# A change to a kernel

A Trainium2 kernel in raw Bass. Each change is traced through the code before it is run; then its result is given, and at the end why.

## The inputs

From the reference program:

~~~python
D_MODEL = 1024
BATCH = 1
SEQ = 256
DEPTH = 2
CHUNK = 64
N_EVEN = (DEPTH + 1) // 2
N_ODD = DEPTH // 2
EPS = 1e-6
ADA_SCALE = 0.5
MIX_WIDTH = D_MODEL
POOL_WIDTH = MIX_WIDTH // 2
POOL_WINDOWS = (2, 4, 8, 16)
N_POOL = len(POOL_WINDOWS)
POOL_GROUP = POOL_WIDTH // N_POOL
S5_WIDTH = MIX_WIDTH - POOL_WIDTH
S5_GROUP = 16
S5_GROUPS = S5_WIDTH // S5_GROUP
S5_STATE = 64
S5_DT_MIN = 1e-3
S5_DT_MAX = 1e-1
M2_INNER = 2 * D_MODEL
M2_HEADDIM = 64
M2_HEADS = M2_INNER // M2_HEADDIM
M2_GROUPS = 8
M2_HPG = M2_HEADS // M2_GROUPS
M2_STATE = 128
M2_CONV = 4
M2_BC = M2_GROUPS * M2_STATE
M2_CONV_DIM = M2_INNER + 2 * M2_BC
M2_PROJ = M2_INNER + M2_CONV_DIM + M2_HEADS
M2_DT_MIN = 1e-3
M2_DT_MAX = 1e-1
FFN_HIDDEN = 2816
N_EXPERTS = 8
TOP_K = 2
EXPERT_HIDDEN = 3584
kernel_name = "hybrid_pool_s5_ssd_moe_streaming_trunk"
~~~

The reference program's inputs, by name, type and shape:

~~~text
x: float32 [1, 256, 1024]
c: float32 [1, 1024]
ada_w: float32 [2, 1024, 6144]
ada_b: float32 [2, 6144]
norm_g: float32 [2, 4, 1024]
mix_w_in: float32 [1, 1024, 1024]
pool_w: float32 [1, 4, 128, 128]
pool_scale: float32 [1, 512]
s5_lam_re: float32 [1, 32, 64]
s5_lam_im: float32 [1, 32, 64]
s5_log_step: float32 [1, 32]
s5_b_re: float32 [1, 32, 64, 16]
s5_b_im: float32 [1, 32, 64, 16]
s5_c_re: float32 [1, 32, 16, 64]
s5_c_im: float32 [1, 32, 16, 64]
s5_d: float32 [1, 512]
s5_w_glu: float32 [1, 512, 512]
mix_w_out: float32 [1, 1024, 1024]
ffn_w_gate: float32 [1, 1024, 2816]
ffn_w_up: float32 [1, 1024, 2816]
ffn_w_down: float32 [1, 2816, 1024]
m2_w_in: float32 [1, 1024, 6176]
m2_conv_w: float32 [1, 4, 4096]
m2_conv_b: float32 [1, 4096]
m2_dt_bias: float32 [1, 32]
m2_a_log: float32 [1, 32]
m2_d: float32 [1, 32]
m2_norm_g: float32 [1, 2048]
m2_w_out: float32 [1, 2048, 1024]
moe_w_router: float32 [1, 1024, 8]
moe_b_router: float32 [1, 8]
moe_w_gate: float32 [1, 8, 1024, 3584]
moe_w_up: float32 [1, 8, 1024, 3584]
moe_w_down: float32 [1, 8, 3584, 1024]
~~~

## The kernel

This version passes the check below. Parts that the changes do not touch are left out, as marked.

~~~python
from contextlib import ExitStack
import concourse.bass as bass
from concourse import mybir
ALU = mybir.AluOpType
ACT = mybir.ActivationFunctionType
AX = mybir.AxisListType
F32 = mybir.dt.float32
I32 = mybir.dt.int32
P = 128
D = 1024
KC = D // P
TOK = 256
NB = TOK // P
EPS = 1e-6
HALF = 512
NADA = 6 * D // HALF
POOL_WINDOWS = (2, 4, 8, 16)
NQ = 16
# ... lines 19 to 26 left out
TILE = 4096
S5_SLOTS = 4
L1_SLOTS = 6
ROUND = 12582912.0
TWO_PI = 6.283185
# ... lines 32 to 38 stand in the diff
        tiles.append((kind, n, slot))
    head = [("ada0", n) for n in range(4)] + [("mixin", 1), ("mixin", 0)]
    head += [("ada0", n) for n in range(4, NADA)] + [("glu", 0), ("mixout", 0), ("mixout", 1)]
    for n, (kind, i) in enumerate(head):
        put(kind, i, n % S5_SLOTS)
# ... lines 44 to 52 left out
    for n, (kind, i) in enumerate(ffn):
        put(kind, i, (n + 4) % RING)
    l1 = [("xbc", n) for n in range(8)] + [("z", n) for n in range(4)] + [("m2out", n) for n in range(4)]
    for n, (kind, i) in enumerate(l1):
# ... lines 57 to 60 left out
AT = {(kind, n): i for i, (kind, n, _) in enumerate(TILES)}
# ... lines 62 to 65 left out
LAST_SLOT6 = max(i for i, t in enumerate(TILES) if t[2] == 6)
# ... lines 67 to 69 left out
for _i, (_k, _n, _s) in enumerate(TILES):
# ... lines 71 to 89 left out
def hybrid_trunk(nc, a, out):
    with ExitStack() as ctx:
# ... lines 92 to 95 left out
        ps = [ctx.enter_context(nc.psum_tensor(f"bank{i}", [P, HALF], F32)) for i in range(8)]
        ring = sb("ring", [P, RING, TILE])
        x = sb("x", [P, NB, D])
        ident = sb("ident", [P, P])
        tri_after = sb("tri_after", [P, 2, P])
        tri, after = tri_after[:, 0], tri_after[:, 1]
        ones = sb("ones", [P, P])
        slot_iota = sb("slot_iota", [P, P])
        earlier = sb("earlier", [P, NE, NE])
        cols = sb("cols", [P, 3, P])
        mod = sb("mod", [P, 2, 6, KC])
        mod_flat = mod[:, :, :, :].rearrange("p l v k -> p (l v k)")
# ... lines 108 to 125 left out
        def area(at, *shape):
            n = 1
            for s in shape:
                n *= s
            assert at + n <= ARENA, (at, n)
            v = arena[:, at:at + n]
            if len(shape) == 1:
                return v
            names = "abcd"[:len(shape)]
            return v.rearrange(f"p ({' '.join(names)}) -> p {' '.join(names)}",
                               **{k: s for k, s in zip(names, shape)})
        def slot(s, *shape):
            n = 1
            for k in shape:
                n *= k
            names = "abcd"[:len(shape)]
            return ring[:, s, 0:n].rearrange(f"p ({' '.join(names)}) -> p {' '.join(names)}",
                                             **{k: v for k, v in zip(names, shape)})
# ... lines 144 to 153 left out
        def bank(i, *shape):
            n = 1
            for k in shape:
                n *= k
            names = "abcd"[:len(shape)]
            return ps[i][:, 0:n].rearrange(f"p ({' '.join(names)}) -> p {' '.join(names)}",
                                           **{k: v for k, v in zip(names, shape)})
        lam_re, lam_im = cols[:, 0, 96:112], cols[:, 0, 112:128]
        C_PSCALE, C_S5D, C_M2G, C_CONVB, C_C = 64, 68, 72, 88, 120
        def norm_col(layer, i):
# ... lines 164 to 177 stand in the diff
        ys = area(12288, 4, TOK)
        b_raw, bb = area(10240, 2, NQ, 16), area(10752, 2, NQ, 16)
        c_raw = area(12288, 2, 4, P)
        grow = area(13312, D)
        modparts = area(13312, HALF), area(18944, HALF)
# ... lines 183 to 195 stand in the diff
        STEP, LRSTEP, MAG, LR, TAU, PA, FR, FI, PB, PC, INV, SIN1 = range(12)
        prm = hd[:, 0:3].rearrange("p a b c -> p (a b c)").rearrange("p (r q) -> p r q", q=NQ)
        log_step = prm[:, FR:FI + 1].rearrange("p a q -> p (a q)")
        act_f = area(2048, 2, 4, TOK)
# ... lines 200 to 202 left out
        bc = slot(6, 2, NG, TOK)
# ... lines 204 to 222 left out
        slots_flat = cols[:, 2, 0:(2 * NE + 1) * NB * 3]
        slots_of = cols[:, 2, 0:2 * NE * NB * 3].rearrange("p (q e b i) -> p q e b i", q=2, e=NE, b=NB)
        slots = cols[:, 2, 102:108].rearrange("p (b i) -> p b i", b=NB)
# ... lines 226 to 241 left out
        names = """small_in x_dec_in step_dec_in s5_in c_in pw_dec_in l1_in consts t_iota rows_turned cols_ready cT_zero c_ready
            ada_copied ada_turned ada_summed mod_ready inv_ready band_ready
            step_exp step_ready mag_ready inv_tail turn_ready turn_sin tab_ready tab_sin bx_zero bx_ready b_turned bt_ready c_turned ct_zero ct_ready
            xn_ready turned hT_low hT_high gs_ready u_mm u_ready pool_mm pool_in_ready pool_out_mm pool_out
            bu_mm z_ready neg_ready q_ready y_mm yskip ys_ready glu_mm glu_sig yT_ready gg_ready grow_mm grow_ready
# ... lines 247 to 261 left out
            def inc(self, ins, name):
                ins.then_inc(s[name], 1)
                self.n[name] = self.n.get(name, 0) + 1
# ... lines 265 to 312 left out
        def _(sp):
            def part(w, n, total):
# ... lines 315 to 318 left out
            sources = {
                "ada0": lambda n: part(a["ada_w"][0], n, 6 * D), "ada1": lambda n: part(a["ada_w"][1], n, 6 * D),
                "mixin": lambda n: part(a["mix_w_in"][0], n, D), "mixout": lambda n: part(a["mix_w_out"][0], n, D),
                "glu": lambda n: (w_cols(a["s5_w_glu"][0], 0, HALF), 4, HALF),
                "gate": lambda n: part(a["ffn_w_gate"][0], n, FFN), "up": lambda n: part(a["ffn_w_up"][0], n, FFN),
# ... lines 324 to 330 left out
            def small(dst, src):
                sp.dma_start(dst, src).then_inc(s["small_in"], 16)
# ... lines 333 to 342 left out
            for i, (kind, n, sl) in enumerate(TILES):
                src, k, w = sources[kind](n)
                if LAST_USER[i] is not None:
                    sp.wait_ge(s["tile_used"], LAST_USER[i] + 1)
                elif sl == 3:
                    sp.wait_ge(s["rows_turned"], 1)
                elif sl in (4, 5):
# ... lines 350 to 356 stand in the diff
                        for h in range(2):
                            sp.dma_start(c_raw[:, j, :, 64 * h:64 * h + 64],
                                         a[c_name][0].rearrange("(m g) h n -> (g h) m n", m=4)).then_inc(s["c_in"], 16)
                    sp.dma_start(pw, a["pool_w"][0].rearrange("g p n -> p g n")).then_inc(s["pw_dec_in"], 16)
                if (kind, n) == ("ada0", NADA - 1):
                    sp.dma_start(dtw[:, :, :], w_cols(a["m2_w_in"][0], INNER + 4096, HEADS)).then_inc(s["l1_in"], 16)
                    sp.dma_start(rw[:, :, :], w_cols(a["moe_w_router"][0], 0, NE)).then_inc(s["l1_in"], 16)
                    at = 0
                    for b_name, wide in (("m2_dt_bias", HEADS), ("m2_a_log", HEADS), ("m2_d", HEADS), ("moe_b_router", NE)):
                        sp.dma_start(bro[:, at:at + wide], a[b_name].broadcast_to([P, wide])).then_inc(s["l1_in"], 16)
# ... lines 367 to 371 left out
            def load_expert(one, ready, place):
                for what, t, m in ORDER:
                    for h in range(m):
# ... lines 375 to 377 left out
                        if what == "d":
                            dst = piece(at, 1, 2 * D) if m == 4 else piece(at, 2, D)
                            src = wd_pairs[one, :, t * 4 + h:t * 4 + h + 1, :] if m == 4 \
                                else wd[one, :, t * 8 + 2 * h:t * 8 + 2 * h + 2, :]
                        elif m == 4:
                            dst = piece(at, 2, D)
                            src = (wg if what == "g" else wu)[one, :, 2 * h:2 * h + 2, t * D:(t + 1) * D]
                        else:
                            dst = piece(at, 4, HALF)
                            src = (wg if what == "g" else wu)[one, :, 4 * h:4 * h + 4, t * D:t * D + HALF]
                        sp.dma_start(dst, src.rearrange("e p k n -> p (e k) n")).then_inc(piece_full[at], 16)
            def first_pass_ready(n):
                if n < PIECES0:
                    sp.wait_ge(s["tile_used"], MOE0 + n // 2 - RING + 1)
                elif n < PIECES:
                    sp.wait_ge(s["x_ready"], 6)
                else:
                    sp.wait_ge(s["tile_used"], MOE0 + n - PIECES + 1)
            for e in range(NE):
                load_expert(slice(e, e + 1), lambda j: first_pass_ready(e * ITEM + j),
                            lambda j: (e * ITEM + j) % PIECES)
            sp.wait_ge(s["cnt_ready"], 1)
            with sp.register("sp_items") as items:
                sp.reg_mov(items, NE)
                over = sp.value_load(cnt[0:1, 16:17])
                with sp.If(over > 0):
                    sp.wait_ge(s["tile_used"], MOE0 + NE * ITEM)
                    with sp.Fori(0, NE) as e:
                        n = sp.value_load(cnt[0:1, bass.ds(e + NE, 1)])
                        with sp.If(n > 0):
                            k = sp.snap(items)
                            load_expert(bass.ds(e, 1),
                                        lambda j: sp.wait_ge(s["tile_used"], k * ITEM + (MOE0 + j - PIECES0 + 1)),
                                        lambda j: j % PIECES0)
                            sp.reg_add(items, items, 1)
            for b in range(NB):
                sp.wait_ge(s["final"], b + 1)
                sp.dma_start(out[0, b * P:(b + 1) * P, :], x[:, b, :]).then_inc(s["stored"], 16)
            sp.wait_ge(s["stored"], 16 * NB)
        @block.gpsimd
        def _(pool):
            c = Counted(pool)
            g = nc.gpsimd
            for dst, v, op, pattern, cm in (
                    (ident[:, :], 0.0, ALU.not_equal, [[-1, P]], 1), (tri[:, :], 1.0, ALU.is_ge, [[1, P]], -1),
                    (after[:, :], 1.0, ALU.is_gt, [[-1, P]], 1),
                    (earlier[:, :, :], 1.0, ALU.is_gt, [[1, NE], [-1, NE]], 0)):
                c.then(g.memset(dst, v), "consts")
                c.inc(g.affine_select(out=dst, in_=dst, compare_op=op, fill=1.0 if op == ALU.not_equal else 0.0,
# ... lines 427 to 433 left out
            for i, win in enumerate(POOL_WINDOWS):
                c.inc(g.memset(inv_cnt[:, i, 16:TOK], 1.0 / win), "inv_tail")
            c.inc(g.memset(ct, 0.0), "ct_zero")
            c.inc(g.memset(bx, 0.0), "bx_zero")
            for i, win in enumerate(POOL_WINDOWS):
                b = band[:, i]
# ... lines 440 to 447 left out
            for b in range(NB):
                v = band[:, :, b, b * P:(b + 1) * P]
                c.then(g.tensor_tensor(v, v, ident[:, :].unsqueeze(1).broadcast_to([P, 4, P]), ALU.subtract), "band_ready")
            pool.wait_ge(s["tab_sin"], 2)
            for q in range(NQ):
# ... lines 453 to 464 stand in the diff
            pool.wait_ge(s["l1_in"], 96)
            for n in range(NB * NG):
                blk, grp = n // NG, n % NG
                if n >= 2:
                    pool.wait_ge(s["y_ready"], n - 1)
                src = xs[:, blk, TOK * grp:TOK * grp + TOK].rearrange("p (j c) -> p j c", j=4)
                for dst, v in ((xdt, hd[:, DT, blk, 4 * grp:4 * grp + 4]),
                               (xd, bro[:, 2 * HEADS + 4 * grp:2 * HEADS + 4 * grp + 4])):
                    c.inc(g.tensor_tensor(dst[:, n % 2].rearrange("p (j c) -> p j c", j=4), src,
# ... lines 474 to 489 left out
        def _(act):
            c = Counted(act)
            f = nc.scalar.activation
            def load(dst, src, name):
                act.dma_start(dst, src).then_inc(s[name], 16)
            load(x[:, :, :], a["x"][0].rearrange("(b p) d -> p b d", p=P), "x_dec_in")
            load(log_step, a["s5_log_step"].broadcast_to([P, 2 * NQ]), "step_dec_in")
            for i, n in enumerate(("s5_b_re", "s5_b_im")):
                load(b_raw[:, i], a[n][0].rearrange("(q g) n h -> (g n) q h", g=2), "s5_in")
            def ada(i):
# ... lines 500 to 502 left out
                c.inc(f(modparts[i // NADA], ps[6][:, :], ACT.Copy), "ada_copied")
# ... lines 504 to 509 left out
            def y_squares(n, base=0, prescale=None):
                f(sqrt_table[:, n - 1:n], eps[:, 0:1], ACT.Sqrt)
                for k, i in enumerate(OUT_ORDER[n - 1]):
# ... lines 513 to 521 left out
            def hT_high(n, n_mod, shift, dst=hT):
                act.wait_ge(s["turned"], n)
                act.wait_ge(s["gs_ready"], n)
                act.wait_ge(s["mod_ready"], n_mod)
                for kc in range(KC // 2, KC):
                    c.inc(f(dst[:, kc], bank(kc // 2, 2, TOK)[:, kc % 2], ACT.Identity, bias=shift[:, kc:kc + 1],
                            scale=gs[:, kc:kc + 1]), "hT_high")
            def grow_rows(n, dst, base=4):
                act.wait_ge(s["grow_mm"], n)
                for h in range(2):
                    c.inc(f(dst[:, HALF * h:HALF * h + HALF], ps[base + h][:, :], ACT.Copy), "grow_ready")
# ... lines 533 to 536 left out
            c.inc(f(cT[:, :, 0], cols[:, 1, C_C:C_C + KC], ACT.Silu), "c_ready")
            act.wait_ge(s["step_dec_in"], 16)
            for h in range(2):
                rows_h = slice(64 * h, 64 * h + 64)
                c.inc(f(prm[rows_h, STEP], log_step[rows_h, h:2 * NQ:2], ACT.Exp), "step_exp")
            act.wait_ge(s["step_ready"], 1)
            c.inc(f(prm[:, MAG], prm[:, LRSTEP], ACT.Exp), "mag_ready")
            ada(0)
            act.wait_ge(s["turn_ready"], 1)
            for row in (SIN1, PB):
# ... lines 547 to 560 stand in the diff
                qs = slice(half * NQ // 2, (half + 1) * NQ // 2)
                for k in range(2):
                    if k:
                        c.inc(f(tables[:, 1, qs], tables[:, 1, qs], ACT.Sin, bias=quarter_turn[:, 0:1], scale=-TWO_PI), "tab_sin")
                    else:
                        c.inc(f(tables[:, 0, qs], tables[:, 0, qs], ACT.Sin, scale=TWO_PI), "tab_sin")
# ... lines 567 to 574 stand in the diff
            act.wait_ge(s["ct_zero"], 1)
            for h in range(2):
                for j in range(4):
# ... lines 578 to 592 stand in the diff
                c.inc(f(ys[:, m], ys[:, m], ACT.Gelu_apprx_tanh), "ys_ready")
            def negate(q):
                act.wait_ge(s["z_ready"], 2 * q + 1)
                if q >= 2:
                    act.wait_ge(s["q_ready"], 2 * (q - 1))
                c.inc(f(zz[q % 2][:, 2], zz[q % 2][:, 0], ACT.Copy, scale=-1.0), "neg_ready")
# ... lines 599 to 612 stand in the diff
                    gelu((q - 6) // 4)
            negate(NQ - 1)
            gelu(3)
            for m in range(4):
                act.wait_ge(s["glu_mm"], m + 1)
                c.inc(f(uT[:, m], ps[m][:, 0:TOK], ACT.Sigmoid), "glu_sig")
            act.wait_ge(s["ada_turned"], NADA)
            grow_rows(1, grow)
            act.wait_ge(s["q_ready"], 2 * NQ)
# ... lines 622 to 626 left out
            hT_high(2, 2, mod[:, 0, 3])
# ... lines 628 to 639 left out
            hT_high(3, 3, mod[:, 1, 0])
# ... lines 641 to 645 left out
            def xs_copy(m):
                act.wait_ge(s["xs_turned"], 2 * m + 2)
                c.inc(f(xs[:, :, 2 * P * m:2 * P * (m + 1)], bank(4 + m % 2, NB, 2 * P), ACT.Copy), "xs_ready")
# ... lines 649 to 654 left out
            for n in range(32):
                act.wait_ge(s["conv_done"], n + 1)
                if n < 16:
                    if n >= 2:
                        act.wait_ge(s["xs_turned"], n - 1)
                    dst = xsT[:, n % 2]
                else:
                    if n == 16:
                        act.wait_ge(s["tile_used"], LAST_SLOT6 + 1)
                    dst = bc[:, n // 8 - 2, n % 8]
                c.inc(f(dst, conv[:, n % 2], ACT.Silu), "silu_done")
                if n == 4:
                    act.wait_ge(s["cs_mm"], 1)
                    act.wait_ge(s["ada_turned"], turn_of(2 * NADA - 1) + 1)
                    c.then(f(csrow, ps[6][0:NB * HEADS, 2 * P:3 * P], ACT.Copy), "act_step")
# ... lines 670 to 673 left out
                if n in (21, 25):
                    h = (n - 21) // 4
                    act.wait_ge(s["b_turned1"], 4 * h + 4)
                    c.inc(f(btok[:, 4 * h:4 * h + 4], bank(4 + h, 4, P), ACT.Copy), "btok_ready")
# ... lines 678 to 744 left out
        def _(dve):
            c = Counted(dve)
            v = nc.vector
            tt, ts, stt = v.tensor_tensor, v.tensor_scalar, v.scalar_tensor_tensor
# ... lines 749 to 774 left out
            def scale_cols(n, n_mod, scale, g):
                dve.wait_ge(s["mod_ready"], n_mod)
                if n > 1:
                    dve.wait_ge(s["hT_high"], 4 * (n - 1))
                c.then(stt(gs[:, :], scale, 1.0, g, ALU.add, ALU.mult), "gs_ready")
            def hT_low(n, shift, dst=hT):
                dve.wait_ge(s["turned"], n)
                for kc in range(KC // 2):
                    c.inc(ts(dst[:, kc], bank(kc // 2, 2, TOK)[:, kc % 2], gs[:, kc:kc + 1], shift[:, kc:kc + 1],
                             ALU.mult, ALU.add), "hT_low")
            def gate_cols(n, gate, g):
                dve.wait_ge(s["mod_ready"], c.n["mod_ready"])
# ... lines 787 to 789 left out
            def residual(n, n_sq, n_root, rows_, base=0, prescaled=False):
                def finish(b):
                    col = slice(2 + b, 3 + b)
# ... lines 793 to 797 left out
                    c.inc(stt(x[:, b], tmp[:, b], rst[:, col], x[:, b], ALU.mult, ALU.add), "x_ready")
                dve.wait_ge(s["grow_ready"], 2 * n)
                for k, i in enumerate(OUT_ORDER[n - 1]):
# ... lines 801 to 805 left out
                    at = slice(HALF * (i % 2), HALF * (i % 2) + HALF)
# ... lines 807 to 818 left out
            c.then(v.tensor_copy(cols[:, :, :], bank(0, 3, P)), "cols_ready")
            c.then(ts(prm[:, LR], lam_re, -1e-4, None, ALU.min), step)
            dve.wait_ge(s["t_iota"], 1)
            for i, win in enumerate(POOL_WINDOWS):
# ... lines 823 to 834 left out
            c.inc(stt(prm[:, PB], prm[:, TAU], 0.25, prm[:, PB], ALU.add, ALU.subtract), "turn_ready")
# ... lines 836 to 844 left out
            for dst, p1, p2, op in ((FR, PA, PB, ALU.add), (FI, PB, PA, ALU.subtract)):
                c.then(tt(prm[:, dst], prm[:, p1], prm[:, LR], ALU.mult), step)
                c.then(tt(prm[:, PC], prm[:, p2], lam_im, ALU.mult), step)
                c.then(tt(prm[:, dst], prm[:, dst], prm[:, PC], op), step)
                c.then(tt(prm[:, dst], prm[:, dst], prm[:, INV], ALU.mult), step)
            dve.wait_ge(s["s5_in"], 32)
            fr = prm[:, FR].unsqueeze(2).broadcast_to([P, NQ, 16])
            fi = prm[:, FI].unsqueeze(2).broadcast_to([P, NQ, 16])
            for dst, other, op in ((0, 1, ALU.subtract), (1, 0, ALU.add)):
                c.then(tt(bb[:, dst], b_raw[:, dst], fr, ALU.mult), step)
                c.then(tt(bb_tmp, b_raw[:, other], fi, ALU.mult), step)
                c.then(tt(bb[:, dst], bb[:, dst], bb_tmp, op), step)
            dve.wait_ge(s["bx_zero"], 1)
# ... lines 858 to 864 stand in the diff
                tS, tC = tables[:, 0, qs], tables[:, 1, qs]
                for q in range(quarter * NQ // 4, (quarter + 1) * NQ // 4):
                    c.inc(ts(tables[:, 0, q], t_row, prm[:, TAU, q:q + 1], None, ALU.mult), step)
                dve.wait_ge(s[step], c.n[step])
                c.then(ts(tC, tS, ROUND, -ROUND, ALU.add, ALU.add), step)
                c.then(tt(tS, tS, tC, ALU.subtract), step)
                c.inc(stt(tC, tS, -1.0, tS, ALU.mult, ALU.max), "tab_ready" if quarter % 2 else step)
            table_turns(0)
            mods(0, 4)
            scale_cols(1, 1, mod[:, 0, 1], norm_col(0, 0))
            hT_low(1, mod[:, 0, 0])
            table_turns(1)
# ... lines 877 to 893 stand in the diff
                c.then(tt(bu[:, 1], t[:, 0], bu[:, 1], ALU.subtract), step)
                if q >= 2:
                    dve.wait_ge(s["q_ready"], 2 * (q - 1))
                for k in range(2):
                    c.inc(v.tensor_tensor_scan(zz[q % 2][:, k], prm[:, MAG, q:q + 1].broadcast_to([P, TOK]), bu[:, k],
                                               0.0, ALU.mult, ALU.add), "z_ready")
                if q in (6, 10, 14):
                    skip((q - 6) // 4)
                dve.wait_ge(s["z_ready"], 2 * (q + 1))
            skip(3)
            mods(4, NADA)
            gate_cols(1, mod[:, 0, 2], norm_col(0, 1))
            gate_cols(2, mod[:, 0, 5], norm_col(0, 3))
            for m in range(4):
                dve.wait_ge(s["glu_sig"], m + 1)
                c.inc(tt(yT[:, 4 + m], ys[:, m], uT[:, m], ALU.mult), "yT_ready")
            residual(1, 6, 1, grow)
            norm_x(2)
            scale_cols(2, 2, mod[:, 0, 4], norm_col(0, 2))
            hT_low(2, mod[:, 0, 3])
# ... lines 914 to 925 left out
            gate_cols(3, mod[:, 1, 2], norm_col(1, 1))
            residual(2, 12, 3, grow)
            norm_x(3)
            scale_cols(3, 3, mod[:, 1, 1], norm_col(1, 0))
            hT_low(3, mod[:, 1, 0])
# ... lines 931 to 934 left out
            c.then(tt(hd[:, DA], bank(6, NB, HEADS), dt_bias, ALU.add), step)
            c.inc(stt(hd[:, TMP0], hd[:, DA], -1.0, hd[:, DA], ALU.mult, ALU.min), "dt_pre")
# ... lines 937 to 941 left out
            c.then(stt(hd[:, DA], hd[:, DT], -1.0, hd[:, TMP1, 0:1].broadcast_to([P, NB, HEADS]), ALU.mult, ALU.mult),
                   "da_ready")
            for n in range(32):
# ... lines 945 to 948 left out
                def tap(k):
                    return cols[:, 2, 32 * k + n:32 * k + n + 1]
                c.then(ts(y, p[:, 0:TOK], tap(3), cols[:, 1, C_CONVB + n:C_CONVB + n + 1], ALU.mult, ALU.add), step)
                for k in (2, 1):
                    c.then(stt(y[:, 3 - k:TOK], p[:, 0:TOK - 3 + k], tap(k), y[:, 3 - k:TOK], ALU.mult, ALU.add), step)
                c.inc(stt(y[:, 3:TOK], p[:, 0:TOK - 3], tap(0), y[:, 3:TOK], ALU.mult, ALU.add), "conv_done")
            scale_cols(4, MODS1, mod[:, 1, 4], norm_col(1, 2))
            dve.wait_ge(s["consts"], 2)
            c.inc(v.tensor_reduce(pick[:, :], ident.rearrange("p (j r) -> p r j", j=4)[:, 0:NE, :], AX.X, ALU.add), "rwg_ready")
# ... lines 958 to 1146 left out
            for b in range(NB):
                c.inc(stt(x[:, b], tmp2[:, b], rst[:, 2 + b:3 + b], x[:, b], ALU.mult, ALU.add), "final")
        @block.tensor
        def _(pe):
            mm, turn = nc.tensor.matmul, nc.tensor.transpose
# ... lines 1152 to 1154 left out
            def chain(out_, pairs, **kw):
                for i, (l, r) in enumerate(pairs):
                    ins = mm(out_, l, r, start=i == 0, stop=i == len(pairs) - 1, **kw)
                return ins
            def stay_warm(n, bk):
                for _ in range(n):
                    mm(ps[bk][:, 0:P], ident[:, :], ident[:, :], start=True, stop=True)
            def first_chain(out_, pairs, n):
                for i, kc in enumerate((0, 4, 1, 5, 2, 6, 3, 7)):
                    pe.wait_ge(s["hT_high" if kc >= 4 else "hT_low"], 4 * (n - 1) + kc % 4 + 1)
                    l, r = pairs[kc]
                    ins = mm(out_, l, r, start=i == 0, stop=i == KC - 1)
                return ins
            def ada_mm(i):
                if i:
                    pe.wait_ge(s["ada_copied"], turn_of(i))
                w = slot(arrived(ADA[i]), KC, HALF)
                for half in range(2):
                    for j in range(4):
                        kc = 2 * j + half
                        ins = mm(ps[6][32 * j:32 * j + 32, :], cT[:, kc, :], w[:, kc, :], start=half == 0, stop=half == 1)
                ins.then_inc(s["tile_used"], 1)
            def ada_turn(i):
                pe.wait_ge(s["ada_copied"], turn_of(i) + 1)
                if i in (NADA, 2 * NADA - 2):
                    pe.wait_ge(s["mod_ready"], 2 if i == NADA else 3)
                for k in range(4):
                    at = 4 * i + k
                    ins = mm(ps[7][:, at:at + 1], modparts[i // NADA][:, P * k:P * k + P], ones[:, 0:1], start=True, stop=True)
                ins.then_inc(s["ada_turned"], 1)
            def turn_x(n):
                for b in range(NB):
                    pe.wait_ge(s["xn_ready"], 2 * (n - 1) + b + 1)
                    for kc in range(KC):
                        ins = turn(ps[kc // 2][:, TOK * (kc % 2) + P * b:TOK * (kc % 2) + P * b + P],
                                   (xn if n > 1 else xn0)[:, b, P * kc:P * kc + P], ident[:, :])
                ins.then_inc(s["turned"], 1)
            def row_products(col, base):
                for kc in range(KC):
                    ins = mm(ps[base + kc // 4][:, P * (kc % 4):P * (kc % 4) + P], col[:, kc:kc + 1].broadcast_to([P, P]),
                             ident[:, :], start=True, stop=True)
# ... lines 1196 to 1199 left out
            for i in range(3):
                ins = turn(ps[0][:, P * i:P * i + P], rows[:, i, :], ident[:, :])
            ins.then_inc(s["rows_turned"], 1)
            stay_warm(WARM_C, 5)
# ... lines 1204 to 1217 stand in the diff
                ada_turn(i)
                if i == 0:
                    pe.wait_ge(s["cols_ready"], 1)
                    turn_x(1)
# ... lines 1222 to 1241 stand in the diff
            for i in range(2):
                for m in range(4):
                    ins = turn(ps[i][:, P * m:P * m + P], c_raw[:, i, m], ident[:, :])
            ins.then_inc(s["c_turned"], 1)
            pe.wait_ge(s["u_ready"], 2)
            def mixin_pool(b):
# ... lines 1248 to 1254 stand in the diff
            def pool_windows(i):
                if i == 0:
# ... lines 1257 to 1306 stand in the diff
            w = slot(arrived(AT["glu", 0]), 4, HALF)
            for m in range(4):
                chain(ps[m][:, 0:TOK], [(w[:, k, P * m:P * m + P], ys[:, k]) for k in range(4)]).then_inc(s["glu_mm"], 1)
            pe.wait_ge(s["gg_ready"], 1)
# ... lines 1311 to 1315 left out
            for h in range(2):
                i = AT["mixout", h]
                w = slot(arrived(i), KC, HALF)
                if h == 0:
                    pe.sem_inc(s["tile_used"], 1)
                for b in range(NB):
                    chain(ps[2 * b + h][:, :], [(yT[:, kc, P * b:P * b + P], w[:, kc]) for kc in range(KC)])\
# ... lines 1323 to 1334 left out
            def ada_columns(n):
                pe.wait_ge(s["ada_summed"], n - 1)
                for k in range(4):
                    at = 4 * (NADA + n) + k
                    ins = mm(ps[7][:, at:at + 1], modsum[:, n % 2, P * k:P * k + P], ones[:, 0:1], start=True, stop=True)
                ins.then_inc(s["tile_used"], 1)
            def ffn_down(t):
                n = 2 if t == 5 else 4
                w = slot(arrived(AT["down", t]), n, D)
                pe.wait_ge(s["f_act"], 4 * t + n)
                for i in range(4):
                    b, h = i // 2, i % 2
                    for j in range(n):
                        ins = mm(ps[i][:, :], act_f[:, t % 2, j, P * b:P * b + P], w[:, j, HALF * h:HALF * h + HALF],
# ... lines 1349 to 1356 left out
            for t in range(6):
                n_f = 2 if t == 5 else 4
                g, u = AT["gate", t], AT["up", t]
                wg = slot(arrived(g), KC, P * n_f)
                wu = slot(arrived(u), KC, P * n_f)
                for j in range(n_f):
                    n = 4 * t + j
                    for k, w in enumerate((wg, wu)):
                        if n:
                            pe.wait_ge(s["f_act" if k else "f_silu"], n)
                        pairs = [(w[:, kc, P * j:P * j + P], hT[:, kc]) for kc in range(KC)]
                        ins = chain(ps[4 + k][:, 0:TOK], pairs) if n or k else first_chain(ps[4][:, 0:TOK], pairs, 2)
# ... lines 1369 to 1437 left out
            pe.wait_ge(s["mod_ready"], MODS1)
# ... lines 1439 to 1535 left out
            for i, kc in enumerate((0, 4, 1, 5, 2, 6, 3, 7)):
                j = i % 4
                pe.wait_ge(s["hT_high" if kc >= 4 else "hT_low"], 12 + kc % 4 + 1)
# ... lines 1539 to 1548 left out
            chain(ps[1][:, 2 * NE:3 * NE], [(ones[:, :], sel[:, 0]), (ones[:, :], sel[:, 1])]).then_inc(s["pos_mm"], 1)
# ... lines 1550 to 1569 left out
            def expert(first_pass, g, k, nb, m, added, after_gate, after_turns):
# ... lines 1571 to 1594 left out
                def turn_hidden(t):
# ... lines 1596 to 1599 left out
                    for b, w in enumerate(bank_columns(nb, m, WIDTHS[t])):
                        for i in range(w // P):
                            if t < 3:
                                at = 2 * P * (i // 2) + i % 2
                                part = sg[:, b, at:at + 2 * P - 1:2]
                            else:
                                part = sg[:, b, P * i:P * i + P]
# ... lines 1607 to 1719 left out
~~~

## The check

Each version is built for the chip and then run in the instruction-level simulator with its race detector on. The run must end, and the outputs must be finite and agree with the reference within bounds. A version can fail by a data race, a semaphore race, a deadlock, NaN or inf, wrong values, a read of memory that it has not written, or a refusal by the build. The simulator fills memory that was never written with NaN and refuses most reads of bytes that still belong to an earlier tile.

## Change 1, to the kernel above

~~~diff
--- before.py
+++ after.py
@@ -32,7 +32,7 @@
 INV_TWO_PI = 0.15915494309189535
 WIDTHS = (512, 512, 512, 256)
 ITEM = 42
-ADA_AT = {4: 4, 5: 5, 7: 6, 8: 7, 10: 8, 11: 9, 13: 10, 14: 11}
+ADA_AT = {4: 4, 6: 5, 8: 6, 9: 7, 11: 8, 12: 9, 14: 10, 15: 11}
 def plan():
     tiles = []
     def put(kind, n, slot):
@@ -164,14 +164,14 @@
             at = (layer * 4 + i) * KC
             return cols[:, 1, at:at + KC]
         tables = ring[:, 4:6, :].rearrange("p k (q t) -> p k q t", q=NQ)
-        bt = slot(6, NQ, 2, P)
+        bt = slot(6, 4, 2, P)
         rows = slot(3, 3, P)
         t_row = s5_tmp[:, :]
         inv_cnt = area(11264, 4, TOK)
         xn0 = area(0, NB, D)
         hT = area(0, KC, TOK)
         yT = area(0, KC, TOK)
-        ct = area(2048, NQ, 2, P)
+        ct = area(2048, NQ, 2, 32)
         band = area(8192, 4, NB, TOK)
         u_tok = area(10240, NB, HALF)
         uT = area(11264, 4, TOK)
@@ -183,13 +183,14 @@
         modsum = area(8192, 2, HALF)
         temps = area(14336, 2, 2, TOK)
         zz = area(7424, 3, TOK), area(16384, 3, TOK)
-        qq = area(17408, 2, 2, 2, TOK)
+        qq = tuple(area(at, 2, 2, TOK) for at in (17408, 18432, 3072, 4096))
+        STEP_BANKS = (2, 3, 1)
         xn = area(14336, NB, D)
         junk_sq = area(16384, 4, HALF)
         sqrt_table = sb("sqrt_table", [P, 4])
         OUT_ORDER = ((0, 2, 1, 3), (0, 1, 2, 3), (0, 1, 2, 3))
         tmp = area(14336, NB, D)
-        bx = area(14336, 2, NQ, P)
+        bx = area(14336, 2, 4, P)
         pw = area(6144, 4, P)
         pool_in = area(6656, 2, TOK)
         bb_tmp = area(7168, NQ, 16)
@@ -350,7 +351,7 @@
                     sp.wait_ge(s["q_ready"], 2 * NQ)
                     sp.wait_ge(s["z_ready"], 2 * NQ)
                 elif sl == 6:
-                    sp.wait_ge(s["bu_mm"], NQ)
+                    sp.wait_ge(s["bu_mm"], NQ // 2)
                 sp.dma_start(slot(sl, k, w), src).then_inc(ring_full[sl], 16)
                 if (kind, n) == ("mixin", 0):
                     for j, c_name in enumerate(("s5_c_re", "s5_c_im")):
@@ -453,12 +454,12 @@
                 if q == NQ // 2:
                     pool.wait_ge(s["tab_sin"], 4)
                 pool.wait_ge(s["z_ready"], 2 * (q + 1))
-                if q >= 2:
-                    pool.wait_ge(s["y_mm"], q - 1)
+                if q >= 4:
+                    pool.wait_ge(s["y_mm"], q // 2 - 1)
                 for k in range(2):
                     if k:
                         pool.wait_ge(s["neg_ready"], q + 1)
-                    c.inc(g.tensor_tensor(qq[:, q % 2, k], zz[q % 2][:, k:k + 2],
+                    c.inc(g.tensor_tensor(qq[q % 4][:, k], zz[q % 2][:, k:k + 2],
                                           tables[:, 1 - k, q:q + 1, :].broadcast_to([P, 2, TOK]), ALU.mult), "q_ready")
             pool.wait_ge(s["xs_ready"], 8)
             pool.wait_ge(s["da_ready"], 1)
@@ -547,14 +548,12 @@
                 c.inc(f(prm[:, row], prm[:, row], ACT.Sin, scale=TWO_PI), "turn_sin")
             def bt_copy(i):
                 act.wait_ge(s["b_turned"], i + 1)
-                c.inc(f(bt[:, 2 * i:2 * i + 2], bank((4 if i < 2 else 6) + i % 2, 2, 2, P), ACT.Copy), "bt_ready")
+                c.inc(f(bt[:, 2 * i:2 * i + 2], bank(6 + i, 2, 2, P), ACT.Copy), "bt_ready")
             ada(1)
             ada(2)
             ada(3)
+            hT_high(1, 1, mod[:, 0, 0])
             for i in range(2):
-                bt_copy(i)
-            hT_high(1, 1, mod[:, 0, 0])
-            for i in range(2, 4):
                 bt_copy(i)
             def table_sines(half):
                 act.wait_ge(s["tab_ready"], half + 1)
@@ -567,8 +566,6 @@
             table_sines(0)
             act.wait_ge(s["band_ready"], 6)
             for h in range(2):
-                for i in range(4 + 2 * h, 6 + 2 * h):
-                    bt_copy(i)
                 act.wait_ge(s["u_mm"], h + 1)
                 c.inc(f(uT[:, 2 * h:2 * h + 2], bank(4 + h, 2, TOK), ACT.Copy), "u_ready")
             act.wait_ge(s["c_turned"], 1)
@@ -578,15 +575,15 @@
                     at = 32 * j + 16 * h
                     for i in range(2):
                         src = bank(i, 4, P)[64 * h:64 * h + 64, :, at:at + 16]
-                        dst = ct[64 * h:64 * h + 64, j:NQ:4, i, at:at + 16]
+                        dst = ct[64 * h:64 * h + 64, j:NQ:4, i, 16 * h:16 * h + 16]
                         c.inc(f(dst, src, ACT.Copy), "ct_ready")
             table_sines(1)
             def pool_to_sbuf(i):
                 act.wait_ge(s["pool_mm"], i + 1)
-                c.inc(f(pool_in[:, i % 2], ps[i % 2][:, 0:TOK], ACT.Copy), "pool_in_ready")
+                c.inc(f(pool_in[:, i % 2], ps[0][:, 0:TOK], ACT.Copy), "pool_in_ready")
             def pool_scaled(i):
                 act.wait_ge(s["pool_out_mm"], i + 1)
-                c.inc(f(yT[:, i], ps[i % 2][:, TOK:HALF], ACT.Copy,
+                c.inc(f(yT[:, i], ps[0][:, TOK:HALF], ACT.Copy,
                         scale=cols[:, 1, C_PSCALE + i:C_PSCALE + i + 1]), "pool_out")
             def gelu(m):
                 act.wait_ge(s["yskip"], m + 1)
@@ -599,14 +596,14 @@
             for q in range(NQ):
                 if q:
                     negate(q - 1)
-                if q < 2:
-                    act.wait_ge(s["u_mm"], 3 + q)
+                if q in (0, 3):
+                    act.wait_ge(s["u_mm"], 3 + q // 3)
                     act.wait_ge(s["bx_ready"], 8)
-                    c.inc(f(u_tok[:, q], ps[q][:, :], ACT.Copy), "u_ready")
-                if 4 <= q < 8:
-                    pool_scaled(q - 4)
-                if 3 <= q < 7:
-                    pool_to_sbuf(q - 3)
+                    c.inc(f(u_tok[:, q // 3], ps[0][:, :], ACT.Copy), "u_ready")
+                if q in (4, 6, 8, 10):
+                    pool_to_sbuf(q // 2 - 2)
+                if q in (5, 7, 9, 11):
+                    pool_scaled(q // 2 - 2)
                 if q in ADA_AT:
                     ada(ADA_AT[q])
                 if q in (6, 10, 14):
@@ -858,7 +855,7 @@
             for h in range(2):
                 for j in range(4):
                     at = 32 * j + 16 * h
-                    c.inc(v.tensor_copy(bx[64 * h:64 * h + 64, :, j:NQ:4, at:at + 16],
+                    c.inc(v.tensor_copy(bx[64 * h:64 * h + 64, :, :, at:at + 16],
                                         bb[64 * h:64 * h + 64, :, j:NQ:4, :]), "bx_ready")
             def table_turns(quarter):
                 qs = slice(quarter * NQ // 4, (quarter + 1) * NQ // 4)
@@ -877,17 +874,17 @@
             table_turns(2)
             table_turns(3)
             def skip(m):
-                dve.wait_ge(s["y_mm"], 4 * m + 4)
+                dve.wait_ge(s["y_mm"], 2 * m + 2)
                 c.inc(stt(ys[:, m], uT[:, m], cols[:, 1, C_S5D + m:C_S5D + m + 1], ps[4 + m % 2][:, 0:TOK],
                           ALU.mult, ALU.add), "yskip")
             dve.wait_ge(s["u_ready"], 2)
-            dve.wait_ge(s["b_turned"], 8)
+            dve.wait_ge(s["b_turned"], 2)
             dve.wait_ge(s["tab_sin"], 2)
             for q in range(NQ):
-                t, bu = temps[:, q % 2], bank(2 + q % 2, 2, TOK)
+                t, bu = temps[:, q % 2], bank(STEP_BANKS[q % 3], 2, TOK)
                 if q == NQ // 2:
                     dve.wait_ge(s["tab_sin"], 4)
-                dve.wait_ge(s["bu_mm"], q + 1)
+                dve.wait_ge(s["bu_mm"], q // 2 + 1)
                 c.then(tt(t, bu, tables[:, 0, q:q + 1, :].broadcast_to([P, 2, TOK]), ALU.mult), step)
                 c.then(tt(bu, bu, tables[:, 1, q:q + 1, :].broadcast_to([P, 2, TOK]), ALU.mult), step)
                 c.inc(tt(bu[:, 0], bu[:, 0], t[:, 1], ALU.add), step)
@@ -1204,14 +1201,10 @@
             pe.wait_ge(s["c_ready"], 1)
             pe.wait_ge(s["consts"], 9)
             def b_turn(i):
-                if i == 0:
-                    pe.wait_ge(s["bx_ready"], 8)
-                if i == 2:
-                    pe.wait_ge(s["mod_ready"], 1)
-                if i >= 4:
-                    pe.wait_ge(s["bt_ready"], i - 1)
+                pe.wait_ge(s["bx_ready"], 8)
+                pe.wait_ge(s["mod_ready"], 1)
                 for k in range(4):
-                    ins = turn(ps[(4 if i < 2 else 6) + i % 2][:, P * k:P * k + P], bx[:, k % 2, 2 * i + k // 2], ident[:, :])
+                    ins = turn(ps[6 + i][:, P * k:P * k + P], bx[:, k % 2, 2 * i + k // 2], ident[:, :])
                 ins.then_inc(s["b_turned"], 1)
             for i in range(3):
                 ada_mm(i)
@@ -1222,20 +1215,16 @@
                 if i == 1:
                     stay_warm(WARM_ADA, 5)
             ada_mm(3)
-            b_turn(0)
-            b_turn(1)
             ada_turn(3)
             w = slot(arrived(AT["mixin", 1]), KC, HALF)
-            pe.wait_ge(s["bt_ready"], 2)
             for m in range(4):
                 pairs = [(w[:, kc, P * m:P * m + P], hT[:, kc]) for kc in range(KC)]
                 dst = ps[4 + m // 2][:, TOK * (m % 2):TOK * (m % 2) + TOK]
                 ins = chain(dst, pairs) if m else first_chain(dst, pairs, 1)
                 if m % 2:
                     ins.then_inc(s["u_mm"], 1)
-                if m < 3:
-                    b_turn(2 * m + 2)
-                    b_turn(2 * m + 3)
+                if m < 2:
+                    b_turn(m)
             pe.wait_ge(s["u_mm"], 2)
             pe.sem_inc(s["tile_used"], 1)
             pe.wait_ge(s["c_in"], 64)
@@ -1248,7 +1237,9 @@
                 w = slot(arrived(AT["mixin", 0]), KC, HALF)
                 if b == 0:
                     pe.wait_ge(s["ct_ready"], 16)
-                chain(ps[b][:, :], [(hT[:, kc, P * b:P * b + P], w[:, kc]) for kc in range(KC)]).then_inc(s["u_mm"], 1)
+                else:
+                    pe.wait_ge(s["u_ready"], 3)
+                chain(ps[0][:, :], [(hT[:, kc, P * b:P * b + P], w[:, kc]) for kc in range(KC)]).then_inc(s["u_mm"], 1)
                 if b:
                     pe.wait_ge(s["u_mm"], 4)
                     pe.sem_inc(s["tile_used"], 1)
@@ -1257,50 +1248,57 @@
                     pe.wait_ge(s["u_ready"], 4)
                     pe.wait_ge(s["band_ready"], 6)
                     pe.wait_ge(s["pw_dec_in"], 16)
-                if i >= 2:
-                    pe.wait_ge(s["pool_out"], i - 1)
-                chain(ps[i % 2][:, 0:TOK], [(u_tok[:, b, P * i:P * i + P], band[:, i, b]) for b in range(NB)])\
+                else:
+                    pe.wait_ge(s["pool_out"], i)
+                chain(ps[0][:, 0:TOK], [(u_tok[:, b, P * i:P * i + P], band[:, i, b]) for b in range(NB)])\
                     .then_inc(s["pool_mm"], 1)
             def pool_products(i):
                 pe.wait_ge(s["pool_in_ready"], i + 1)
-                chain(ps[i % 2][:, TOK:HALF], [(pw[:, i], pool_in[:, i % 2])]).then_inc(s["pool_out_mm"], 1)
-            def s5_out(q):
-                pe.wait_ge(s["q_ready"], 2 * (q + 1))
-                m = q // 4
-                if q % 4 == 0 and m >= 2:
+                chain(ps[0][:, TOK:HALF], [(pw[:, i], pool_in[:, i % 2])]).then_inc(s["pool_out_mm"], 1)
+            def s5_out(p):
+                pe.wait_ge(s["q_ready"], 4 * (p + 1))
+                m = p // 2
+                if p % 2 == 0 and m >= 2:
                     pe.wait_ge(s["yskip"], m - 1)
-                z = qq[:, q % 2]
                 for i in range(2):
-                    for k, part in enumerate((z[:, 0, i], z[:, 1, i])):
-                        ins = mm(ps[4 + m % 2][:, 0:TOK], ct[:, q, i], part, start=q % 4 == 0 and i == 0 and k == 0,
-                                 stop=q % 4 == 3 and i == 1 and k == 1)
+                    for k in range(2):
+                        for q in (2 * p, 2 * p + 1):
+                            at = 32 * (q % 4)
+                            ins = mm(ps[4 + m % 2][at:at + 32, 0:TOK], ct[:, q, i], qq[q % 4][:, k, i],
+                                     start=i == 0 and k == 0, stop=i == 1 and k == 1)
                 ins.then_inc(s["y_mm"], 1)
-            def s5_in(q):
-                if q >= 2:
-                    pe.wait_ge(s["z_ready"], 2 * (q - 1))
-                if q >= 4:
-                    pe.wait_ge(s["bt_ready"], q // 2 + 1)
+            def s5_in(p):
+                if p:
+                    pe.wait_ge(s["z_ready"], 2 * (2 * p - 1))
+                if p % 4 == 0:
+                    pe.wait_ge(s["bt_ready"], p // 4 + 1)
                 for k in range(2):
-                    ins = mm(ps[2 + q % 2][:, TOK * k:TOK * k + TOK], bt[:, q, k], uT[:, q // 4], start=True, stop=True)
+                    for q in (2 * p, 2 * p + 1):
+                        at = slice(32 * (q % 4), 32 * (q % 4) + 32)
+                        ins = mm(bank(STEP_BANKS[q % 3], 2, TOK)[:, k], bt[at, q // 4, k], uT[at, q // 4],
+                                 start=True, stop=True)
                 ins.then_inc(s["bu_mm"], 1)
-            s5_in(0)
-            for q in range(NQ):
-                if q + 1 < NQ:
-                    s5_in(q + 1)
+            def beside(q):
                 if q - 1 in ADA_AT:
                     ada_turn(ADA_AT[q - 1])
-                if q >= 2:
-                    s5_out(q - 2)
                 if q < 2:
                     mixin_pool(q)
-                if 4 <= q < 8:
-                    pool_products(q - 4)
-                if 3 <= q < 7:
-                    pool_windows(q - 3)
+                if q in (5, 7, 9, 11):
+                    pool_products(q // 2 - 2)
+                if q in (4, 6, 8, 10):
+                    pool_windows(q // 2 - 2)
                 if q in ADA_AT:
                     ada_mm(ADA_AT[q])
-            s5_out(NQ - 2)
-            s5_out(NQ - 1)
+            s5_in(0)
+            for p in range(NQ // 2):
+                beside(2 * p)
+                if p + 1 < NQ // 2:
+                    s5_in(p + 1)
+                if p:
+                    s5_out(p - 1)
+                beside(2 * p + 1)
+            s5_out(NQ // 2 - 1)
+            beside(NQ)
             pe.wait_ge(s["ys_ready"], 4)
             pe.wait_ge(s["pool_out"], 4)
             pe.wait_ge(s["z_ready"], 2 * NQ)
~~~

### Trace

1. The hunks, in order.
   - `ADA_AT`: steps for ada0 tiles 4 to 11.
   - `bt` shrinks to 4x2x128 in slot 6. `ct` shrinks to 16x2x32 at 2048.
   - `qq` becomes four areas. `STEP_BANKS = (2, 3, 1)` is new. `bx` shrinks to 2x4x128.
   - SP's slot 6 wait becomes `bu_mm` 8.
   - Pool: `y_mm` threshold and `qq[q % 4]`.
   - ACT: `bt_copy` reads banks 6 and 7, two calls after `hT_high`; `ct` destination columns; pool branch moves to bank 0; new step numbers.
   - DVE: `bx` copy, `skip` threshold, `b_turned` 2, banks for `bu`, `bu_mm` threshold.
   - PE: `b_turn`, `mixin_pool`, pool windows/products, paired `s5_out`/`s5_in`, `beside`.

2. Is the packed B layout right? The copy sends `bb[64h.., :, j:NQ:4, :]`, shape [64,2,4,16], to `bx[64h.., :, :, at:at+16]`, shape [64,2,4,16], at = 32j+16h. Group m then holds q=4m+j at columns 32j to 32j+31, and the opposite 16 columns of each half stay zero from the `bx` memset. `b_turn(i)` turns part k%2 of group 2i+k//2 to column P*k, and `bank(6 + i, 2, 2, P)` reads it as [group, part, P]. Hence `bt[at, q // 4, k]` is 32 rows by 128 states, matched by `uT[at, q // 4]`. The values agree with the old zero-padded product.

3. Operand rules of `s5_in`. Both operands start at 0, 32, 64 or 96 with K=32, which the TensorE page of the Trainium skill allows as a row tile. The PSUM page warns that two different row tiles must not write one bank together. Pair 0 is q=0,1 in banks 2,3; pair 1 is q=2,3 in banks 1,2; pair 2 is q=4,5 in banks 3,1; pair 7 is q=14,15 in banks 1,2. Inside a pair the banks always differ, and k=0 and k=1 of one q share both bank and row tile. The danger would be across pairs.

4. Across pairs, q=2p takes the bank of 2p-3 and q=2p+1 that of 2p-2. `pe.wait_ge(s["z_ready"], 2 * (2 * p - 1))` gives 2, 6, 10, ..., 26, meaning steps up to 2p-2 have been scanned. Pair 1 needs bank 2 from q=0: value 2 covers it. Pair 2 needs banks of q=1 and q=2: value 6 covers both. Pair 7 needs q=11 and q=12: 26 covers both. DVE at q=2p-1 is in the third bank, so there is no collision.

5. Who last used bank 1 before q=2? The C transposes, read by ACT's `ct` copies. `beside(0)` runs `mixin_pool(0)` with `ct_ready` 16 before `s5_in(1)`. The order is established there.

6. Bank 0 in the pool branch. `mixin_pool(0)` follows `ct_ready` 16. `mixin_pool(1)` waits `u_ready` 3, given by ACT's q=0 copy (u_mm 3). ACT's q=3 copy waits u_mm 4, fills `u_tok[:, 1]`, and `pool_windows(0)` waits `u_ready` 4. Then `pool_products(0)` waits `pool_in_ready` 1 and `pool_windows(1)` waits `pool_out` 1; window 3 waits 3. Every bank 0 access alternates between PE and ACT under a wait.

7. Banks 6 and 7. `b_turn(0)` overwrites bank 6 after `ada_turn(3)` waited for ACT's copy. `b_turn(1)` overwrites bank 7 columns 0 to 15, which `mod_ready` 1 says are consumed. Could `ada_mm(4)` overwrite bank 6 before `bt_copy(0)`? `s5_in(0)` waits `bt_ready` 1. Could `ada_turn(4)` hit bank 7 before `bt_copy(1)`? `s5_in(4)`, with `bt_ready` 2, comes later than `beside(5)`. However `ada_turn(4)` waits for an ACT copy, and `mixin_pool(0)` for `ct_ready` 16, both later than `bt_copy(1)` in ACT's strict FIFO; that ACT copy's completion marks the earlier read.

8. Dropping the PE wait on `bt_ready` 2 before the u chains: banks 4 and 5 no longer carry B transposes, so the reason for it is gone.

9. `s5_out`. `ct` columns 16h..16h+15 are filled per half, the rest zeroed; output at 32*(q%4) gives partition 32j+16h+c, as before. Each q starts once at i=0,k=0 and owns its quadrant, so one start does not clear its neighbour's bits (zero regions are bank x quadrant). `ada_mm` interleaves column tiles the same legal way. Sharing a bank among column tiles is allowed by the PSUM page. `q_ready` 4(p+1) covers both q. Bank 4 for m=2 waits `yskip` 1; bank 5 for m=3 waits 2. `skip(m)` waits y_mm 2m+2, both pairs. The increment on the last matmul is sound because matmuls complete in order.

10. `qq` reuse. Pool q=4 and 5 wait y_mm 1 (q 0,1 consumed); q=6,7 wait 2; q=15 waits 6, pair 5 (q 10,11) consumed, and its buffer was q=11's. The areas: 17408..18431, 18432..19455, 3072..4095, 4096..5119. `ct` ends at 3071 and `pw` starts at 6144. The low two lie in the old `ct`, which the old code zeroed early and read to the last y product, so any tenant in that span would have met it. `act_f` comes after the glu stage.

11. `bx` ends at 15359, exactly the span of `temps`; DVE waits `b_turned` 2 before writing. `zz[1]` at 16384 and `qq[0]` no longer overlap it. `u_tok` over `b_raw`/`bb` keeps `bx_ready` 8.

12. Deadlock, first trips. PE: s5_in(0), beside(0), s5_in(1) on z_ready 2, beside(1) on `u_ready` 3, beside(2), s5_in(2) on 6, s5_out(0) on q_ready 4. DVE q=2 needs q_ready 2, and Pool q=0 needs negate(0), first in ACT's q=1. All are reachable.

13. Middle trips. PE p=3: beside(6) runs window 1 and ada_mm(5); s5_in(4) needs z_ready 14, whose last step is q=6, scanned before `skip(0)`. `skip(0)` needs y_mm 2 from s5_out(1), issued at p=2. ACT q=6 does negate(5), window copy, ada(5), gelu(0); gelu needs only that skip. At q=10, gelu(1) needs y_mm 4 from s5_out(3) at p=4, needing q_ready 16 and negate(7). No cycle.

14. Last trips. beside(14) runs ada_mm(10); s5_out(6) needs q_ready 28, negate(13), which opens ACT's q=14. beside(15) turns 10 and multiplies 11, ACT copies 11 at q=15 and then negates 15; s5_out(7) follows; beside(16) turns 11. All twelve tiles are used in TILES order. The copy lines of `ada` are partly left out.

15. SP's slot 6 wait: `bu_mm` reaches exactly 8 after the last read of `bt`. Glu's banks 0 to 3 remain behind `pool_out` 4 and `z_ready` 32.

16. Forecast: no fault was met. The riskiest new access is the row-tiled write into the three rotating banks, closed by `pe.wait_ge(s["z_ready"], 2 * (2 * p - 1))`. Remaining doubt sits in left-out lines. The version should pass.

Verdict before the run: it passes the check (chance of passing: 84 in 100).

### Result

The version passed the check. It also gave the right result on a Trainium2 chip.

## Why change 1 passed

A near version failed with a data race:

~~~text
PsumBankConflict: PSUM bank conflict (core 0): PE WRITE(bank4) and the earlier DVE READ(bank4) both use PSUM bank 4, partitions 0-31, and nothing orders them: the earlier instruction is DVE instruction #128 and engine PE is only synchronized with DVE instructions through #127.
[cut]
~~~

From that version to this one (the hunks that bear on the fault; 5 others are left out):

~~~diff
--- before.py
+++ after.py
@@ -185,5 +185,5 @@
         zz = area(7424, 3, TOK), area(16384, 3, TOK)
         qq = tuple(area(at, 2, 2, TOK) for at in (17408, 18432, 3072, 4096))
-        STEP_BANKS = (2, 3, 5)
+        STEP_BANKS = (2, 3, 1)
         xn = area(14336, NB, D)
         junk_sq = area(16384, 4, HALF)
@@ -876,5 +876,5 @@
             def skip(m):
                 dve.wait_ge(s["y_mm"], 2 * m + 2)
-                c.inc(stt(ys[:, m], uT[:, m], cols[:, 1, C_S5D + m:C_S5D + m + 1], bank(4, 2, TOK)[:, m % 2],
+                c.inc(stt(ys[:, m], uT[:, m], cols[:, 1, C_S5D + m:C_S5D + m + 1], ps[4 + m % 2][:, 0:TOK],
                           ALU.mult, ALU.add), "yskip")
             dve.wait_ge(s["u_ready"], 2)
@@ -1263,5 +1265,5 @@
                         for q in (2 * p, 2 * p + 1):
                             at = 32 * (q % 4)
-                            ins = mm(bank(4, 2, TOK)[at:at + 32, m % 2], ct[:, q, i], qq[q % 4][:, k, i],
+                            ins = mm(ps[4 + m % 2][at:at + 32, 0:TOK], ct[:, q, i], qq[q % 4][:, k, i],
                                      start=i == 0 and k == 0, stop=i == 1 and k == 1)
                 ins.then_inc(s["y_mm"], 1)
~~~

The easiest place to break is the DVE read of the y sums. `skip(0)` runs at the end of q=6. On PE, `s5_in(4)` waits `z_ready` 14, the last scan of q=6, and then `s5_out(2)` opens m=1. Its `q_ready` 12 covers only q=0 to 5, and the `yskip` wait applies only for `m >= 2`, so nothing orders `s5_out(2)` after `skip(0)`.

The kernel holds because `ps[4 + m % 2][at:at + 32, 0:TOK]` sends m=1 to bank 5 while `skip(0)` reads bank 4. Reuse is guarded: m=2 waits `yskip` 1, and m=3 waits 2.

The near version used `bank(4, 2, TOK)[:, m % 2]`, so both halves shared bank 4, since `STEP_BANKS` had taken bank 5. Its message fits: the last scan of q=6 is likely DVE #127, the last one PE knows, and `skip(0)` likely #128. The message does not name the lines.

The rule is the PSUM page's, and the message enforces it: two engines must be ordered per bank and 32-partition quadrant, and disjoint columns do not help. Moving the third step bank to 1 needed the pool branch confined to bank 0.

The trace in hindsight. The forecast was right. Step 9 decided it: alternating banks 4 and 5, with `yskip` 1 for m=2 and 2 for m=3. Steps 4 to 6 closed the price of that choice, the reuse of bank 1 and the single bank 0. Step 9 did not ask about m=1, which has no `yskip` wait and is safe only because its bank differs. Step 10 closed the low `qq` areas partly by inference from the old `ct` span, and step 14 left the copy lines of `ada` open; the pass settles both for the simulator, and the chip result was right too.

To carry over. When accumulators and step buffers are redistributed over PSUM banks, check for each group's first write whether the previous group's reader is ordered before it, or sits in another bank; different columns of one bank do not separate PE from DVE.
